# A change to a kernel

A Trainium2 kernel in raw Bass for eight cores. Each change is traced through the code before it is run; then its result is given, and at the end why.

## The reference

~~~python
import jax, jax.numpy as jnp
from jax import lax
import numpy as np
D_MODEL = 1024
BATCH = 8
SEQ = 4096
DEPTH = 1
HEAD_DIM = 128
HEADS_PER_GROUP = 4
DILATED_GROUPS = ((128, 1), (512, 4), (2048, 16))
N_GROUPS = 3
N_ATTN_HEADS = N_GROUPS * HEADS_PER_GROUP
ATTN_WIDTH = N_ATTN_HEADS * HEAD_DIM
ATTN_OUT_WIDTH = HEADS_PER_GROUP * HEAD_DIM
BLOCK = 128
CONV_WIDTH = D_MODEL
CONV_K = 3
D_FF = 4 * D_MODEL
N_MOD = 6
IN_COLS = 3 * ATTN_WIDTH + 3 * CONV_WIDTH + 2 * D_MODEL
EPS = 1e-6
NEG_INF = -1e30
kernel_name = "hybrid_dilated_attn_shortconv_gated_block"
def rmsnorm(x, g):
    xf = x.astype(jnp.float32)
    y = xf * lax.rsqrt(jnp.mean(xf * xf, axis=-1, keepdims=True) + EPS)
    return (y * g.astype(jnp.float32)).astype(x.dtype)
def alibi_slopes(n):
    return 2.0 ** (-8.0 * jnp.arange(1, n + 1, dtype=jnp.float32) / n)
def dilated_window_attention(q, k, v, window, dilation, slopes):
    B, S, H, E = q.shape
    n_win = window // dilation
    span = dilation * BLOCK
    s_pad = -(-S // span) * span
    L = s_pad // dilation
    nb = L // BLOCK
    def to_blocks(t):
        t = jnp.pad(t, ((0, 0), (0, s_pad - S), (0, 0), (0, 0)))
        t = t.reshape(B, L, dilation, H, E).transpose(0, 2, 1, 3, 4)
        return t.reshape(B, dilation, nb, BLOCK, H, E)
    def with_prev(t):
        prev = jnp.concatenate([jnp.zeros_like(t[:, :, :1]), t[:, :, :-1]], axis=2)
        return jnp.concatenate([prev, t], axis=3)
    qb = to_blocks(q)
    kw = with_prev(to_blocks(k))
    vw = with_prev(to_blocks(v))
    scores = jnp.einsum('brnqhe,brnkhe->brnhqk', qb, kw,
                        preferred_element_type=jnp.float32) * (E ** -0.5)
    qi = jnp.arange(BLOCK)[:, None]
    kj = jnp.arange(2 * BLOCK)[None, :]
    delta = BLOCK + qi - kj
    in_window = (delta >= 0) & (delta <= n_win)
    has_key = (jnp.arange(nb)[:, None, None] > 0) | (kj[None] >= BLOCK)
    mask = in_window[None] & has_key
    bias = -slopes[:, None, None] * (delta * dilation).astype(jnp.float32)
    scores = jnp.where(mask[:, None], scores + bias, NEG_INF)
    m = jnp.max(scores, axis=-1, keepdims=True)
    p = jnp.exp(scores - m)
    denom = jnp.sum(p, axis=-1, keepdims=True)
    o = jnp.einsum('brnhqk,brnkhe->brnqhe', p, vw.astype(jnp.float32))
    o = o / jnp.swapaxes(denom, 3, 4)
    lse = (m + jnp.log(denom))[..., 0]
    o = o.reshape(B, dilation, L, H, E).transpose(0, 2, 1, 3, 4).reshape(B, s_pad, H, E)[:, :S]
    lse = lse.transpose(0, 1, 2, 4, 3).reshape(B, dilation, L, H)
    lse = lse.transpose(0, 2, 1, 3).reshape(B, s_pad, H)[:, :S]
    return o, lse
def causal_short_conv(u, w):
    return lax.conv_general_dilated(
        u, w[:, None, :].astype(u.dtype), window_strides=(1,), padding=[(CONV_K - 1, 0)],
        dimension_numbers=('NWC', 'WIO', 'NWC'), feature_group_count=u.shape[-1])
def setup_inputs(seed: int = 0) -> dict:
    key = jax.random.key(seed)
    ks = jax.random.split(key, 16)
    f32 = jnp.float32
    nrm = lambda k, shape, s: jax.random.normal(k, shape, f32) * s
    return {
        "x": jax.random.normal(ks[0], (BATCH, SEQ, D_MODEL), f32),
        "c": jax.random.normal(ks[1], (BATCH, D_MODEL), f32),
        "w_ada": nrm(ks[2], (DEPTH, D_MODEL, N_MOD * D_MODEL), D_MODEL ** -0.5),
        "b_ada": nrm(ks[3], (DEPTH, N_MOD * D_MODEL), 0.01),
        "g_norm_mix": 1.0 + nrm(ks[4], (DEPTH, D_MODEL), 0.02),
        "w_in": nrm(ks[5], (DEPTH, D_MODEL, IN_COLS), D_MODEL ** -0.5),
        "b_gate": nrm(ks[6], (DEPTH, 2 * D_MODEL), 0.01),
        "conv_w": nrm(ks[7], (DEPTH, CONV_K, CONV_WIDTH), CONV_K ** -0.5),
        "w_branch_attn": nrm(ks[8], (DEPTH, ATTN_OUT_WIDTH, D_MODEL), ATTN_OUT_WIDTH ** -0.5),
        "w_branch_conv": nrm(ks[9], (DEPTH, CONV_WIDTH, D_MODEL), CONV_WIDTH ** -0.5),
        "w_out": nrm(ks[10], (DEPTH, D_MODEL, D_MODEL), D_MODEL ** -0.5),
        "g_norm_mlp": 1.0 + nrm(ks[11], (DEPTH, D_MODEL), 0.02),
        "w_mlp_in": nrm(ks[12], (DEPTH, D_MODEL, D_FF), D_MODEL ** -0.5),
        "w_mlp_out": nrm(ks[13], (DEPTH, D_FF, D_MODEL), D_FF ** -0.5),
        "g_norm_final": 1.0 + nrm(ks[14], (D_MODEL,), 0.02),
    }
def reference(x, c, w_ada, b_ada, g_norm_mix, w_in, b_gate, conv_w, w_branch_attn,
              w_branch_conv, w_out, g_norm_mlp, w_mlp_in, w_mlp_out, g_norm_final):
    B, S, D = x.shape
    slopes = alibi_slopes(N_ATTN_HEADS)
    widths = [ATTN_WIDTH] * 3 + [CONV_WIDTH] * 3 + [D_MODEL]
    split_pts = [int(s) for s in np.cumsum(widths)]
    c_act = jax.nn.silu(c)
    for l in range(DEPTH):
        mod = (c_act @ w_ada[l] + b_ada[l])[:, None, :]
        shift1, scale1, gate1, shift2, scale2, gate2 = jnp.split(mod, N_MOD, axis=-1)
        h = rmsnorm(x, g_norm_mix[l]) * (1.0 + scale1) + shift1
        proj = h @ w_in[l]
        q, k, v, cb, cc, cx, g_a, g_b = jnp.split(proj, split_pts, axis=-1)
        q = q.reshape(B, S, N_ATTN_HEADS, HEAD_DIM)
        k = k.reshape(B, S, N_ATTN_HEADS, HEAD_DIM)
        v = v.reshape(B, S, N_ATTN_HEADS, HEAD_DIM)
        outs, lses = [], []
        for gi, (window, dilation) in enumerate(DILATED_GROUPS):
            hs = slice(gi * HEADS_PER_GROUP, (gi + 1) * HEADS_PER_GROUP)
            o_g, lse_g = dilated_window_attention(q[:, :, hs], k[:, :, hs], v[:, :, hs],
                                                  window, dilation, slopes[hs])
            outs.append(o_g)
            lses.append(lse_g)
        w_grp = jax.nn.softmax(jnp.stack(lses), axis=0)
        o_attn = jnp.einsum('gbsh,gbshe->bshe', w_grp, jnp.stack(outs))
        y_attn = o_attn.reshape(B, S, ATTN_OUT_WIDTH).astype(x.dtype) @ w_branch_attn[l]
        u = causal_short_conv(cc * cx, conv_w[l])
        y_conv = (cb * u) @ w_branch_conv[l]
        ba, bb = jnp.split(b_gate[l], 2)
        merged = jax.nn.sigmoid(g_a + ba) * y_attn + jax.nn.sigmoid(g_b + bb) * y_conv
        x = x + gate1 * (merged @ w_out[l])
        h2 = rmsnorm(x, g_norm_mlp[l]) * (1.0 + scale2) + shift2
        x = x + gate2 * (jnp.square(jax.nn.relu(h2 @ w_mlp_in[l])) @ w_mlp_out[l])
    return rmsnorm(x, g_norm_final)
~~~

## The kernel

This version passes the check below. Parts that the changes do not touch are left out, as marked.

~~~python
import numpy as np
import concourse.bass as bass
import concourse.mybir as mybir
from concourse.alu_op_type import AluOpType as ALU
from concourse.bass_utils import run_bass_kernel_spmd
F32 = mybir.dt.float32
BF16 = mybir.dt.bfloat16
AF = mybir.ActivationFunctionType
D = 1024
S = 4096
NT = S // 128
KC = D // 128
DFF = 4096
IN_COLS = 9728
EPS = 1e-6
DIL = (1, 4, 16)
N_HEADS = 12
ENGS = ('pe', 'act', 'dve', 'pool', 'sp')
QSEMS = {'sp': 24, 'pool': 8, 'act': 8}
NEG = -30000.0
ROWB = 207 * 1024
CELL = 64
class Op:
    __slots__ = ('eng', 'fn', 'deps', 'is_dma', 'signal', 'rank', 'sem', 'cnt', 'prev', 'idx')
class Prog:
    def __init__(self):
        self.ops = {e: [] for e in ENGS}
        self.last = {}
        self.users = {}
        self.seen = {}
# ... lines 31 to 56 left out
    def add(self, eng, fn, reads=(), writes=(), rk=(), wk=(), is_dma=False, extra=()):
        op = Op()
        op.eng = eng
        op.fn = fn
        op.is_dma = is_dma
        op.signal = False
        op.rank = 0
        op.sem = None
        op.cnt = 0
        op.prev = None
        op.idx = len(self.ops[eng])
        rc = set(rk)
        for a in reads:
            rc.update(self.cells(a))
        wc = set(wk)
        for a in writes:
            wc.update(self.cells(a))
        deps = {}
        def dep(o):
            if o.is_dma:
                deps[id(o)] = o
            else:
                have = deps.get(o.eng)
                if have is None or have.idx < o.idx:
                    deps[o.eng] = o
        for c in rc | wc:
            w = self.last.get(c)
            if w is not None:
                dep(w)
        for c in wc:
            u = self.users.get(c)
            if u:
                for o in u.values():
                    dep(o)
                self.users[c] = {}
            self.last[c] = op
        me = id(op) if is_dma else eng
        for c in rc - wc:
            u = self.users.get(c)
            if u is None:
                u = self.users[c] = {}
            u[me] = op
        for o in extra:
            dep(o)
        op.deps = list(deps.values())
        self.ops[eng].append(op)
        return op
    def emit(self, nc):
# ... lines 105 to 116 left out
        psem = {e: nc.alloc_semaphore('prog_' + e) for e in ('pe', 'act', 'dve', 'pool')}
        for q in ENGS:
# ... lines 119 to 121 left out
            sems = [nc.alloc_semaphore('dma_%s_%d' % (q, i)) for i in range(n_s)]
            recent = [None] * n_s
            n = 0
            for op in self.ops[q]:
                if op.is_dma:
                    i = n % n_s
                    op.sem = sems[i]
                    op.prev = recent[i]
                    op.cnt = (recent[i].cnt if recent[i] is not None else 0) + 16
                    recent[i] = op
                    n += 1
        prog = self
        def emit_eng(e, E):
            known = {}
            def need(waits, d, pec):
                if d.is_dma:
                    key, val = d.sem, d.cnt
                else:
                    if d.eng == 'pe' and pec:
                        return
                    key, val = psem[d.eng], d.rank
                    assert val > 0
                k = id(key)
                if k not in waits or waits[k][1] < val:
                    waits[k] = (key, val)
            for op in prog.ops[e]:
                waits = {}
                pec = (e == 'pe' and not op.is_dma)
                for d in op.deps:
                    need(waits, d, pec)
                if op.is_dma and op.prev is not None:
                    need(waits, op.prev, False)
                for k, (sem, val) in waits.items():
                    if known.get(k, 0) >= val:
                        continue
                    E.wait_ge(sem, val)
                    known[k] = val
                if op.fn is None:
                    continue
                ins = op.fn(E)
                if op.is_dma:
                    ins.then_inc(op.sem, 16)
                elif op.signal:
                    ins.then_inc(psem[e], 1)
        with nc.Block() as block:
            @block.tensor
            def _(E):
                emit_eng('pe', E)
            @block.scalar
            def _(E):
                emit_eng('act', E)
            @block.vector
            def _(E):
                emit_eng('dve', E)
            @block.gpsimd
            def _(E):
                emit_eng('pool', E)
            @block.sync
            def _(E):
                emit_eng('sp', E)
class Builder:
    def __init__(self):
        nc = self.nc = bass.Bass('TRN2', target_bir_lowering=False)
        self.P = Prog()
        self.big = nc.alloc_sbuf_tensor('big', [128, ROWB // 4], F32)
        self.ps = [nc.alloc_psum_tensor('ps%d' % b, [128, 512], F32) for b in range(8)]
        self.stores = []
        self.bank = 0
    def din(self, name, shape, dt=F32):
        return self.nc.dram_tensor(name, list(shape), dt, kind='ExternalInput').ap()
    def dint(self, name, shape, dt):
        return self.nc.dram_tensor(name, list(shape), dt, kind='Internal').ap()
    def f32(self, kb, n, parts=128):
        o = int(kb * 1024)
        assert o % 64 == 0 and o + 4 * n <= ROWB, (kb, n)
        return self.big[0:parts, o // 4: o // 4 + n]
    def bf16(self, kb, n, parts=128):
        o = int(kb * 1024)
        assert o % 64 == 0 and o + 2 * n <= ROWB, (kb, n)
        return self.big[0:parts, o // 4: o // 4 + n // 2].bitcast(BF16)
    def psf(self, b):
        return self.ps[b][:, :]
    def psb(self, b):
        return self.ps[b][:, :].bitcast(BF16)
    def next_bank(self):
        b = self.bank % 8
        self.bank += 1
        return b
    def mm(self, out, lhsT, rhs, start, stop):
        return self.P.add('pe', lambda E: E.matmul(out, lhsT=lhsT, rhs=rhs, start=start, stop=stop),
                          reads=[lhsT, rhs], writes=[out])
    def tr(self, out, in_, identity):
        return self.P.add('pe', lambda E: E.transpose(out=out, in_=in_, identity=identity),
                          reads=[in_, identity], writes=[out])
    def act(self, out, in_, func, bias=None, scale=None, accum=None):
        kw = {}
        rd = [in_]
        wr = [out]
        if bias is not None:
            kw['bias'] = bias
            rd.append(bias)
        if scale is not None:
            kw['scale'] = scale
            if not isinstance(scale, float):
                rd.append(scale)
        if accum is not None:
            kw['accum_out'] = accum
            wr.append(accum)
        return self.P.add('act', lambda E: E.activation(out=out, in_=in_, func=func, **kw), reads=rd, writes=wr)
    def tt(self, eng, out, a, b, op):
        return self.P.add(eng, lambda E: E.tensor_tensor(out=out, in0=a, in1=b, op=op), reads=[a, b], writes=[out])
    def ts(self, eng, out, a, s1, s2, op0, op1=None):
        rd = [a] + [s for s in (s1, s2) if s is not None and not isinstance(s, float)]
        kw = {} if op1 is None else {'op1': op1}
        return self.P.add(eng, lambda E: E.tensor_scalar(out=out, in0=a, scalar1=s1, scalar2=s2, op0=op0, **kw),
                          reads=rd, writes=[out])
    def stt(self, eng, out, a, s, b, op0, op1):
        rd = [a, b] + ([] if isinstance(s, float) else [s])
        return self.P.add(eng, lambda E: E.scalar_tensor_tensor(out=out, in0=a, scalar=s, in1=b, op0=op0, op1=op1),
                          reads=rd, writes=[out])
    def cp(self, eng, out, a):
        return self.P.add(eng, lambda E: E.tensor_copy(out=out, in_=a), reads=[a], writes=[out])
    def memset(self, eng, out, v):
        return self.P.add(eng, lambda E: E.memset(out, v), writes=[out])
    def dma(self, q, out, in_, rk=(), wk=(), store=False, after=()):
        o = self.P.add(q, lambda E: E.dma_start(out=out, in_=in_), reads=[in_], writes=[out], rk=rk, wk=wk,
                       is_dma=True, extra=after)
        if store:
            self.stores.append(o)
        return o
def front(B, io, C):
    P = B.P
    hT, idb, ones32, modc, onesc = C['hT'], C['idb'], C['ones32'], C['modc'], C['ones32'][:, 0:1]
    ring = [B.f32(68.5 + 8 * i, 2048) for i in range(3)]
    half_ring = [B.f32(k + 4 * i, 1024) for k, m in ((68.5, 6), (108.5, 4)) for i in range(m)]
    accm = B.f32(92.5, 2048)
    wv = [B.bf16(100.5 + 8 * i, 8 * 512).rearrange('p (k n) -> p k n', k=8) for i in range(3)]
    xt = [B.f32(k, D) for k in (124.5, 128.5, 140.5, 144.5, 156.5, 160.5)]
    xn = [B.bf16(172.5 + 2 * i, D) for i in range(4)]
    junk = B.bf16(180.5, D)
    vst = [B.bf16(194.5 + 4 * i, 2048).rearrange('p (j i e) -> p j i e', j=4, i=4) for i in range(3)]
    vlast = [B.bf16(k, 2048).rearrange('p (j i e) -> p j i e', j=4, i=4) for k in (124.5, 128.5, 172.5)]
    id32 = B.f32(206.5, 128)
    n = {'v': 0, 'g': 0}
    def load_x(t):
        if t < 8:
            for i in range(4):
                r = t * 512 + i * 128
                B.dma('sp', xt[(t * 4 + i) % 6], io['x'][r:r + 128, :])
    B.dma('sp', C['c_sb'], io['ccol'])
    B.dma('sp', id32, io['ident'])
    load_x(0)
    def ada_load(p, k):
        B.dma('sp', ring[(p * 8 + k) % 3], io['wa2'][p - 1, k])
    def ada(p, k):
        w, c = ring[(p * 8 + k) % 3], C['cact'][:, k:k + 1]
        if k == 0:
            return B.ts('dve', accm, w, c, None, ALU.mult)
        return B.stt('dve', accm, w, c, accm, ALU.mult, ALU.add)
    def ada_half(h, k):
        B.dma('sp', half_ring[(h * 8 + k) % 10], io['wa1'][h, k])
    def sum_half(h, k):
        hs = slice(h * 1024, (h + 1) * 1024)
        w, c = half_ring[(h * 8 + k) % 10], C['cact'][:, k:k + 1]
        if k == 0:
            return B.ts('dve', accm[:, hs], w, c, None, ALU.mult)
# ... lines 288 to 300 left out
    def stats(t):
        st = C['stat'][t]
        tiles = [xt[(t * 4 + i) % 6] for i in range(4)]
        for i in range(4):
            o = B.act(junk, tiles[i], AF.Square, accum=st[:, i:i + 1])
        B.ts('dve', st[:, 0:4], st[:, 0:4], 1.0 / D, EPS, ALU.mult, ALU.add)
        B.act(st[:, 4:8], st[:, 0:4], AF.Sqrt)
        P.add('dve', lambda E: E.reciprocal(out=st[:, 8:12], in_=st[:, 4:8]), reads=[st[:, 4:8]],
              writes=[st[:, 8:12]])
        for i in range(4):
            B.ts('dve', xn[i], tiles[i], st[:, 8 + i:9 + i], None, ALU.mult)
        return o
    def flip(t, kp):
        b = B.next_bank()
        for kk in range(2):
            k = kp * 2 + kk
            for i in range(4):
                c0 = kk * 512 + i * 128
                B.tr(B.psb(b)[:, c0:c0 + 128], xn[i][:, k * 128:(k + 1) * 128], idb)
        if t == 0:
            B.act(hT[:, t, kp * 2:kp * 2 + 2, :], B.psb(b).rearrange('p (k t) -> p k t', k=2), AF.Copy)
            return
        for kk in range(2):
            k = kp * 2 + kk
            B.act(hT[:, t, k, :], B.psb(b)[:, kk * 512:(kk + 1) * 512], AF.Identity,
                  bias=modc[:, 8 + k:9 + k], scale=modc[:, k:k + 1])
    stats(0)
    for kp in range(4):
        flip(0, kp)
    direct = (2, 5, 7)
    pm = B.psf(B.next_bank())
    def columns(q0, w, rhs):
        for c in range(8):
            B.mm(pm[:, q0 + c:q0 + c + 1], w[:, c * 128:(c + 1) * 128], rhs, True, True)
    for q, (h, k) in enumerate(pieces):
        dst, bias = (modc[:, 8:16], C['bcol'][:, 0:8]) if h == 0 else (modc[:, 0:8], C['bcol'][:, 8:16])
        if k in direct:
# ... lines 338 to 341 left out
            if k == 7:
                B.tt('dve', dst, pm[:, h * 32 + 8:h * 32 + 16], bias, ALU.add)
                for c0 in (h * 32 + 16, h * 32, h * 32 + 24):
                    B.tt('dve', dst, pm[:, c0:c0 + 8], dst, ALU.add)
        else:
            o = sum_half(h, k)
        if q + 10 < 16:
            ada_half(*pieces[q + 10])
        if q == 8:
            C['load_w'](0, after=[o])
            B.dma('pool', wv[0], io['wv'][0], after=[o])
    load_x(1)
    B.stt('dve', modc[:, 0:8], modc[:, 0:8], 1.0, C['gcol'][:, 0:8], ALU.add, ALU.mult)
    for k in range(8):
        B.ts('dve', hT[:, 0, k, :], hT[:, 0, k, :], modc[:, k:k + 1], modc[:, 8 + k:9 + k], ALU.mult, ALU.add)
    def gate_bias(v, col0):
        m0 = 16 if v == 0 else 40
        for k in range(8):
            blk = accm[:, col0 + k * 128:col0 + (k + 1) * 128]
            B.stt('dve', blk, idb, C['bcol'][:, m0 + k:m0 + k + 1], blk, ALU.mult, ALU.add)
    def gate_rows(v, col0, bank):
        for half in range(2):
# ... lines 364 to 368 left out
    def sums(col0, bank):
        b = bank()
        for k in range(8):
            B.mm(B.psf(b)[:, k:k + 1], accm[:, col0 + k * 128:col0 + (k + 1) * 128], onesc, True, True)
        return B.psf(b)[:, 0:8]
    def late_piece(q):
        p, k = 1 + q // 8, q % 8
        def piece(bank):
            ada(p, k)
            if q + 3 < 16:
                ada_load(1 + (q + 3) // 8, (q + 3) % 8)
            if k == 7:
                gate_bias(p - 1, 0 if p == 1 else 1024)
        return piece
    def end_1(bank):
        gate_rows(0, 0, bank)
        B.tt('dve', modc[:, 24:32], sums(1024, bank), C['bcol'][:, 24:32], ALU.add)
    def end_2(bank):
        gate_rows(1, 1024, bank)
# ... lines 388 to 391 left out
    def value(t, g, i):
        b = C['fill_bank']() if t == 7 and g else B.next_bank()
        at = slice(i * 128, (i + 1) * 128) if g == 0 else slice(i, 512, 4)
        for k in range(8):
            B.mm(B.psf(b), hT[:, t, k, at], wv[g][:, k, :], k == 0, k == 7)
        s = vlast[g] if t == 7 else vst[n['g'] % 3]
        src = B.psf(b).rearrange('p (j e) -> p j e', j=4)
        n['v'] += 1
        if n['v'] % 2:
            B.cp('dve', s[:, :, i, :], src)
        else:
            B.act(s[:, :, i, :], src, AF.Copy)
        if i < 3:
            return
        n['g'] += 1
        if g < 2:
            dst = io['vd'][4 * g:4 * g + 4, :, 4 * t:4 * t + 4, :].rearrange('j p i e -> p j (i e)')
            B.dma('sp', dst, s.rearrange('p j i e -> p j (i e)'), wk=[('vd', g, t)])
            return
        for a in range(4):
            c = t // 4 * 16 + a * 4
            dst = io['vd'][8:12, t % 4 * 32:t % 4 * 32 + 32, c:c + 4, :].rearrange('j p i e -> p j (i e)')
            B.dma('sp', dst, s[a:128:4].rearrange('p j i e -> p j (i e)'), wk=[('vd', 2, t, a)])
    work = [(0, -1), (0, 0), (1, -1), (1, 0), (0, 1), (1, 1), (0, 2), (1, 2)]
    work += [(t, g) for t in range(2, 8) for g in range(-1, 3)]
    for t, g in work:
        if g < 0:
            for u in C['qk'](0, t):
                u(B.next_bank)
            if t >= 2:
                B.dma('sp', io['hTd'][t], hT[:, t], wk=[('hTd', t)])
            if t == 2:
                C['load_bias'](0)
                C['load_bias'](1)
            if t == 3:
                C['load_w'](1, after=[P.ops['pe'][-1]])
            if t == 0:
                o = stats(1)
                load_x(2)
                for p in (1, 2):
                    B.dma('pool', wv[p], io['wv'][p], after=[o])
            continue
        for i in range(4):
            value(t, g, i)
            if t >= 1 and g == 1 and i == 0 and t < 7:
                stats(t + 1)
                load_x(t + 2)
            if t >= 1 and g == 2 and t < 7:
                flip(t + 1, i)
            if t >= 1 and (g == 0 and i == 1 or t % 2 == 0 and g == 1 and i == 2):
                late.pop(0)(B.next_bank)
        if g == 0:
            C['load_v0'](t)
        if t == 0 and g == 0:
            for kp in range(4):
                flip(1, kp)
            for q in range(3):
                ada_load(1, q)
        if t == 7 and g == 1:
            C['scores'](0)
            C['scores'](1)
class Attention:
    def __init__(self, B, io, C):
        self.B, self.io, self.C = B, io, C
        self.acc = B.f32(100.5, 2 * S).rearrange('p (c t) -> p c t', c=2)
        self.q = [B.bf16(132.5, S), B.bf16(140.5, S)]
        self.k = [B.bf16(148.5, S), B.bf16(156.5, S)]
        self.v = [B.bf16(164.5 + 8 * i, S).rearrange('p (b e) -> p b e', b=32) for i in range(2)]
        self.w = [B.bf16(182.5 + 4 * i, 8 * 256).rearrange('p (k m n) -> p k m n', k=8, m=2) for i in range(2)]
        self.bias = [B.f32(190.5 + 2 * i, 512) for i in range(2)]
        self.sb = [B.f32(194.5 + 2 * i, 512) for i in range(3)]
        self.p = [B.bf16(200.5 + i, 512) for i in range(3)]
        self.psum = [B.bf16(205.5 + i / 2, 256).rearrange('p (b q) -> p b q', b=2) for i in range(3)]
        self.heads = [(j, g) for j in range(4) for g in (0, 2, 1)]
        self.fill = 0
        self.sums, self.inv = [], []
# ... lines 468 to 470 left out
    def load_w(self, hi, after=()):
# ... lines 472 to 476 left out
    def load_v0(self, t):
        self.B.dma('sp', self.v[0][:, 4 * t:4 * t + 4, :], self.io['vd'][0][:, 4 * t:4 * t + 4, :], rk=[('vd', 0, t)])
    def load_v(self, hi):
        j, g = self.heads[hi]
        rk = [('vd', g, t) for t in range(8)] if g < 2 else [('vd', 2, t, a) for t in range(8) for a in range(4)]
        self.B.dma('sp', self.v[hi % 2], self.io['vd'][4 * g + j], rk=rk)
    def qk(self, hi, t, kdve=lambda t: False):
        B = self.B
# ... lines 485 to 507 left out
    def scores(self, step):
        B = self.B
# ... lines 510 to 527 left out
    def pv(self, step):
        B = self.B
# ... lines 530 to 550 left out
        st = r + d * 128 * m
# ... lines 552 to 557 left out
    def finalize(self):
        B = self.B
# ... lines 560 to 569 left out
    def run(self, last_fill, load_next):
# ... lines 571 to 573 left out
        for step in range(192):
# ... lines 575 to 584 left out
            if step == 0 or (pm == 14 and hi < 11):
                H = 1 if step == 0 else hi + 2
# ... lines 587 to 613 left out
class Tail:
    def __init__(self, B, io, C):
        self.B, self.io, self.C = B, io, C
        self.wc = [B.bf16(k, 8 * 384).rearrange('p (k m n) -> p k m n', k=8, m=3) for k in (180.5, 20.5, 26.5)]
        self.hc = [B.bf16(4.5 + 8 * i, 8 * 512).rearrange('p (k t) -> p k t', k=8) for i in range(2)]
        self.yT = B.bf16(40.5, 8 * 512).rearrange('p (k t) -> p k t', k=8)
        self.ccs = [B.f32(k, 512) for k in (48.5, 203.5)]
        self.ub = [B.f32(50.5 + 2 * i, 512) for i in range(2)]
        self.tb = [B.f32(60.5 + 2 * i, 512) for i in range(2)]
        self.z = [B.f32(54.5 + 2.0625 * i, 514) for i in range(2)]
        g0 = (132.5, 148.5, 164.5)
        self.wg = [B.bf16(k, 28 * 128).rearrange('p (k n) -> p k n', k=28) for k in g0]
        self.wo = B.bf16(100.5, 8 * D).rearrange('p (k n) -> p k n', k=8)
        self.mrg = B.bf16(116.5, 8 * 512).rearrange('p (k t) -> p k t', k=8)
        self.h2s = B.bf16(124.5, 8 * 512).rearrange('p (k t) -> p k t', k=8)
        self.xt = [B.f32(k, D) for k in (139.5, 143.5, 155.5, 159.5)]
        self.xn = [B.bf16(171.5 + 2 * i, D) for i in range(4)]
        self.sa = [B.f32(32.5 + 2 * i, 512) for i in range(2)]
        self.sb = [B.f32(186.5 + 2 * i, 512) for i in range(2)]
        self.tm = [B.f32(36.5 + 2 * i, 512) for i in range(2)]
        self.g1b = B.f32(190.5, D)
        self.junk = B.bf16(196.5, D)
        at = (58.625, 20.5, 48.5, 4.5, 12.5, 40.5, 28.5, 180.5)
        self.w1 = [B.bf16(k, 8 * 512).rearrange('p (k n) -> p k n', k=8) for k in at]
        at = (100.5, 108.5, 116.5, 124.5, 132.5, 140.5, 148.5, 156.5)
        self.w2 = [B.bf16(k, 4 * D).rearrange('p (a n) -> p a n', a=4) for k in at]
        self.fT = B.bf16(68.5, 32 * 512).rearrange('p (j t) -> p j t', j=32)
        self.h2 = [B.bf16(k, 8 * 512).rearrange('p (k t) -> p k t', k=8) for k in (199.0, 164.5)]
        self.xo = [B.f32(172.5 + 4 * i, D) for i in range(2)]
        self.gfb = B.f32(36.5, D)
        self.g2b = B.f32(190.5, D)
        self.rl = [B.f32(k, 512) for k in (56.5, 188.5)]
        self.n = {'conv': 0, 'gate': 0, 'tm': 0, 'st': 0, 'rl': 0, 'cl': 0, 'gl': 0, 'cast': 4}
        self.carry = C['carry']
    def load_conv(self):
        i = self.n['cl']
        if i >= 64:
            return
        self.n['cl'] += 1
        self.B.dma('sp', self.wc[i % 3], self.io['wcb'][i % 8], rk=[('wcb', i % 8)])
    def load_gate(self):
        i = self.n['gl']
        if i >= 64:
            return
        self.n['gl'] += 1
        self.B.dma('sp', self.wg[i % 3], self.io['wgb'][i % 8], rk=[('wgb', i % 8)])
    def load_h(self, t):
        if 2 <= t < 8:
            self.B.dma('sp', self.hc[t % 2], self.io['hTd'][t], rk=[('hTd', t)])
    def load_x(self, t, i):
        r = t * 512 + i * 128
        self.B.dma('sp', self.xt[i], self.io['x'][r:r + 128, :])
    def cast_next(self):
        k = self.n['cast']
        if k < 8:
            self.n['cast'] += 1
            self.B.dma('pool', self.io['w2b'][k], self.io['w2'][k], wk=[('w2b', k)])
    def load_w1(self, j):
        self.B.dma('pool', self.w1[j], self.io['w1'][j])
    def load_w2(self, j):
        self.B.dma('sp', self.w2[j], self.io['w2b'][j], rk=[('w2b', j)])
    def conv_units(self, t):
        B, C = self.B, self.C
# ... lines 677 to 725 left out
    def gate(self, t, f):
        B, C = self.B, self.C
        w = self.wg[self.n['gate'] % 3]
        s = self.n['gate'] % 2
        self.n['gate'] += 1
        h = self.hc[t % 2]
        ts = slice(t * 512, (t + 1) * 512)
        for k0, bias, dst in ((12, C['bgate'][:, f:f + 1], self.sa[s]), (20, C['bgate'][:, 8 + f:9 + f], self.sb[s])):
            b = B.next_bank()
            for k in range(8):
                B.mm(B.psf(b), w[:, k0 + k, :], h[:, k, :], k == 0, k == 7)
            B.act(dst, B.psf(b), AF.Sigmoid, bias=bias)
        b = B.next_bank()
        for k in range(4):
            B.mm(B.psf(b), w[:, k, :], C['oT'][:, k, ts], k == 0, k == 3)
        B.tt('dve', self.tm[s], B.psf(b), self.sa[s], ALU.mult)
        b = B.next_bank()
        for k in range(8):
            B.mm(B.psf(b), w[:, 4 + k, :], self.yT[:, k, :], k == 0, k == 7)
        B.tt('dve', self.sb[s], B.psf(b), self.sb[s], ALU.mult)
        B.tt('pool', self.mrg[:, f, :], self.tm[s], self.sb[s], ALU.add)
        self.load_gate()
    def square(self, src, col):
        self.B.act(self.junk, src, AF.Square, accum=col)
    def rstd(self, st, n):
        B = self.B
        B.ts('dve', st[:, 0:n], st[:, 0:n], 1.0 / D, EPS, ALU.mult, ALU.add)
        B.act(st[:, 4:4 + n], st[:, 0:n], AF.Sqrt)
        B.P.add('dve', lambda E: E.reciprocal(out=st[:, 8:8 + n], in_=st[:, 4:4 + n]),
                reads=[st[:, 4:4 + n]], writes=[st[:, 8:8 + n]])
        return st[:, 8:8 + n]
    def next_stat(self):
        st = self.C['stat'][self.n['st'] % 32]
        self.n['st'] += 1
        return st
    def out(self, t, i):
        B = self.B
        x = self.xt[i]
        for half in range(2):
            hs = slice(half * 512, (half + 1) * 512)
            b = B.next_bank()
            for f in range(8):
                B.mm(B.psf(b), self.mrg[:, f, i * 128:(i + 1) * 128], self.wo[:, f, hs], f == 0, f == 7)
            tm = self.tm[self.n['tm'] % 2]
            self.n['tm'] += 1
            B.tt('dve', tm, B.psf(b), self.g1b[:, hs], ALU.mult)
            B.tt('dve', x[:, hs], tm, x[:, hs], ALU.add)
        r = t * 512 + i * 128
        B.dma('sp', self.io['x1s'][r:r + 128, :], x, wk=[('x1s', t, i)])
        if i == 0:
            self.sums = self.next_stat()
        self.square(x, self.sums[:, i:i + 1])
        if i == 3:
            rs = self.rstd(self.sums, 4)
            for n in range(4):
                B.ts('dve', self.xn[n], self.xt[n], rs[:, n:n + 1], None, ALU.mult)
    def flip(self, t):
        B, C = self.B, self.C
        for kp in range(4):
            b = B.next_bank()
            for kk in range(2):
                k = kp * 2 + kk
                for i in range(4):
                    c0 = kk * 512 + i * 128
                    B.tr(B.psb(b)[:, c0:c0 + 128], self.xn[i][:, k * 128:(k + 1) * 128], C['idb'])
            for kk in range(2):
                k = kp * 2 + kk
                B.act(self.h2s[:, k, :], B.psb(b)[:, kk * 512:(kk + 1) * 512], AF.Identity,
                      bias=C['modc'][:, 24 + k:25 + k], scale=C['modc'][:, 16 + k:17 + k])
        B.dma('sp', self.io['h2d'][t], self.h2s, wk=[('h2d', t)])
    def load_h2(self, t):
        if t < 8:
            self.B.dma('sp', self.h2[t % 2], self.io['h2d'][t], rk=[('h2d', t)])
    def mlp_in(self, t, j):
        B = self.B
        b = B.next_bank()
        for k in range(8):
            B.mm(B.psf(b), self.w1[j // 4][:, k, (j % 4) * 128:(j % 4 + 1) * 128], self.h2[t % 2][:, k, :],
                 k == 0, k == 7)
        rl = self.rl[self.n['rl'] % 2]
        self.n['rl'] += 1
        B.act(rl, B.psf(b), AF.Relu)
        B.tt('dve', self.fT[:, j, :], B.psf(b), rl, ALU.mult)
# ... lines 809 to 812 left out
    def mlp_out(self, t, i):
        B = self.B
        q = t * 4 + i
        x = self.xo[q % 2]
        st = self.next_stat()
        parts = ((0, 512), (512, 512)) if q < 31 else ((0, 512), (512, 256), (768, 256))
        for n, (c0, w) in enumerate(parts):
            hs = slice(c0, c0 + w)
            b = B.next_bank()
            for j in range(32):
                B.mm(B.psf(b)[:, 0:w], self.fT[:, j, i * 128:(i + 1) * 128], self.w2[j // 4][:, j % 4, hs],
                     j == 0, j == 31)
            tm = self.rl[self.n['rl'] % 2][:, 0:w]
            self.n['rl'] += 1
            B.tt('dve', tm, B.psf(b)[:, 0:w], self.g2b[:, hs], ALU.mult)
            B.tt('dve', x[:, hs], tm, x[:, hs], ALU.add)
            if q == 31:
                B.act(self.junk[:, 0:w], x[:, hs], AF.Square, accum=st[:, n:n + 1])
                if n == 0:
                    B.tt('pool', x[:, hs], x[:, hs], self.gfb[:, hs], ALU.mult)
                if n == 1:
                    B.tt('dve', st[:, 0:1], st[:, 0:1], st[:, 1:2], ALU.add)
                    B.ts('dve', st[:, 0:1], st[:, 0:1], 1.0 / D, EPS, ALU.mult, ALU.add)
        if q < 31:
            self.square(x, st[:, 0:1])
            rs = self.rstd(st, 1)
            B.stt('dve', x, x, rs, self.gfb, ALU.mult, ALU.mult)
            B.dma('sp', self.io['out'][q * 128:(q + 1) * 128, :], x, store=True)
        else:
            B.ts('dve', st[:, 3:4], st[:, 2:3], 1.0 / D, st[:, 0:1], ALU.mult, ALU.add)
            B.act(st[:, 4:5], st[:, 3:4], AF.Sqrt)
            rs = st[:, 8:9]
            B.P.add('dve', lambda E: E.reciprocal(out=rs, in_=st[:, 4:5]), reads=[st[:, 4:5]], writes=[rs])
            for n in range(2):
                hs = slice(n * 512, (n + 1) * 512)
                if n == 0:
                    B.act(x[:, hs], x[:, hs], AF.Copy, scale=rs)
                else:
                    B.stt('dve', x[:, hs], x[:, hs], rs, self.gfb[:, hs], ALU.mult, ALU.mult)
                B.dma('sp', self.io['out'][q * 128:(q + 1) * 128, hs], x[:, hs], store=True)
        self.load_xo(q + 2)
# ... lines 854 to 857 left out
    def run(self):
        B, io = self.B, self.io
# ... lines 860 to 864 left out
        for t in range(1, 8):
            for q, u in enumerate(self.conv_units(t)):
                u(B.next_bank)
                if q % 6 == 2:
                    self.load_x(t - 1, q // 6)
            if t == 7:
                self.load_h2(0)
            for i in range(4):
                self.out(t - 1, i)
            if t < 7:
                self.load_h(t + 1)
            for f in range(8):
                self.gate(t, f)
                if f == 1:
                    self.flip(t - 1)
                if f == 3 and t < 6:
                    self.cast_next()
                elif f == 3 and t == 6:
                    self.load_w1(0)
                elif t == 7 and f in (0, 3, 6):
                    self.load_w1(f // 3 + 1)
                if t == 7 and f >= 4:
                    self.load_x(7, f - 4)
        for j in (4, 5, 6, 7):
            self.load_w1(j)
        for j in range(4):
            self.mlp_in(0, j)
        for i in range(4):
            self.out(7, i)
        for j in range(4, 8):
            self.mlp_in(0, j)
        self.flip(7)
        for j in range(8):
            self.load_w2(j)
        B.dma('sp', self.g2b, io['gbd'][1], rk=[('gbd', 1, 0), ('gbd', 1, 1)])
        B.dma('sp', self.gfb, io['gvec'][0:1, :].partition_broadcast(128))
        self.load_xo(0)
        self.load_xo(1)
        for j in range(8, 32):
            self.mlp_in(0, j)
        for t in range(8):
            self.load_h2(t + 1)
            if t:
                for j in range(32):
                    self.mlp_in(t, j)
            for i in range(4):
                self.mlp_out(t, i)
def build_program():
    B = Builder()
    io = {}
    for name, shape in (('x', [S, D]), ('ccol', [128, 8]), ('wa1', [2, 8, 128, D]), ('wa2', [2, 8, 128, 2 * D]),
                        ('gvec', [1, D]), ('bcol', [128, 48]), ('gcol', [128, 24]), ('bgate', [128, 16]),
                        ('convw', [128, 24]), ('wqk', [12, 128, 8, 2, 128]), ('wv', [3, 128, 8, 512]),
                        ('wcv', [8, 128, 8, 3, 128]), ('wgt', [8, 128, 28, 128]), ('wo', [128, 8, D]),
                        ('w1', [8, 128, 8, 512]), ('w2', [8, 128, 4, D]), ('abias', [N_HEADS, 128, 512]),
                        ('ident', [128, 128])):
        io[name] = B.din(name, shape)
    io['out'] = B.nc.dram_tensor('out', [S, D], F32, kind='ExternalOutput').ap()
    for name, shape, dt in (('x1s', [S, D], F32), ('gbd', [2, 128, D], F32), ('w2b', [8, 128, 4, D], BF16), ('vd', [12, 128, 32, 128], BF16), ('hTd', [8, 128, 8, 512], BF16),
                            ('h2d', [8, 128, 8, 512], BF16), ('wcb', [8, 128, 8, 3, 128], BF16),
                            ('wgb', [8, 128, 28, 128], BF16)):
        io[name] = B.dint(name, shape, dt)
    C = {}
    C['idb'] = B.bf16(0, 128)
    C['onesb'] = B.bf16(0.25, 128)
    C['ones32'] = B.f32(0.5, 128)
    C['modc'] = B.f32(1, 32)
    C['bgate'] = B.f32(1.125, 16)
    C['convw'] = B.f32(1.1875, 24)
# ... lines 934 to 942 left out
    pre = []
    def cast(out, in_, wk):
        pre.append(lambda: B.dma('pool', out, in_, wk=wk))
    for c in range(8):
# ... lines 947 to 972 left out
        prev = np.where(dprev <= 128, -c * dprev, NEG)
# ... lines 974 to 979 left out
def make_in_maps(inputs, cores):
# ... lines 981 to 985 left out
    def rows(w):
        return w.reshape(w.shape[0] // 128, 128, w.shape[1]).transpose(1, 0, 2)
    def cut(w, n):
        return [w[:, i:i + n] for i in range(0, w.shape[1], n)]
    q, k, v, cb, cc, cx, ga, gb = np.split(w_in, [1536, 3072, 4608, 5632, 6656, 7680, 8704], axis=1)
# ... lines 991 to 1018 left out
_CACHE = {}
# ... lines 1020 to 1028 left out
~~~

## The check

Each version is built for the chip and then run in the instruction-level simulator with its race detector on. The run must end, and the outputs must be finite and agree with the reference within bounds. A version can fail by a data race, a semaphore race, a deadlock, NaN or inf, wrong values, a read of memory that it has not written, or a refusal by the build. The simulator fills memory that was never written with NaN and refuses most reads of bytes that still belong to an earlier tile.

## Change 1, to the kernel above

~~~diff
--- before.py
+++ after.py
@@ -21,7 +21,7 @@
 ROWB = 207 * 1024
 CELL = 64
 class Op:
-    __slots__ = ('eng', 'fn', 'deps', 'is_dma', 'signal', 'rank', 'sem', 'cnt', 'prev', 'idx')
+    __slots__ = ('eng', 'fn', 'deps', 'is_dma', 'signal', 'rank', 'sem', 'cnt', 'prev', 'idx', 'parts')
 class Prog:
     def __init__(self):
         self.ops = {e: [] for e in ENGS}
@@ -64,6 +64,7 @@
         op.sem = None
         op.cnt = 0
         op.prev = None
+        op.parts = 1
         op.idx = len(self.ops[eng])
         rc = set(rk)
         for a in reads:
@@ -127,7 +128,7 @@
                     i = n % n_s
                     op.sem = sems[i]
                     op.prev = recent[i]
-                    op.cnt = (recent[i].cnt if recent[i] is not None else 0) + 16
+                    op.cnt = (recent[i].cnt if recent[i] is not None else 0) + 16 * op.parts
                     recent[i] = op
                     n += 1
         prog = self
@@ -160,7 +161,8 @@
                     continue
                 ins = op.fn(E)
                 if op.is_dma:
-                    ins.then_inc(op.sem, 16)
+                    for one in (ins if op.parts > 1 else (ins,)):
+                        one.then_inc(op.sem, 16)
                 elif op.signal:
                     ins.then_inc(psem[e], 1)
         with nc.Block() as block:
@@ -179,6 +181,10 @@
             @block.sync
             def _(E):
                 emit_eng('sp', E)
+def cut(a, n, m):
+    return a.rearrange('p (n m d) -> p n m d', n=n, m=m)
+def spread(a, n, m):
+    return a.rearrange('p (n m d) -> p m n d', n=n, m=m)
 class Builder:
     def __init__(self):
         nc = self.nc = bass.Bass('TRN2', target_bir_lowering=False)
@@ -213,6 +219,8 @@
     def tr(self, out, in_, identity):
         return self.P.add('pe', lambda E: E.transpose(out=out, in_=in_, identity=identity),
                           reads=[in_, identity], writes=[out])
+    def blocks(self, out, in_):
+        return self.P.add('dve', lambda E: E.transpose(out=out, in_=in_), reads=[in_], writes=[out])
     def act(self, out, in_, func, bias=None, scale=None, accum=None):
         kw = {}
         rd = [in_]
@@ -243,6 +251,10 @@
         return self.P.add(eng, lambda E: E.tensor_copy(out=out, in_=a), reads=[a], writes=[out])
     def memset(self, eng, out, v):
         return self.P.add(eng, lambda E: E.memset(out, v), writes=[out])
+    def quads(self, out, src, rk):
+        o = self.P.add('sp', lambda E: [E.dma_start(out=out[q * 32:q * 32 + 32], in_=src[q]) for q in range(4)],
+                       writes=[out], rk=rk, is_dma=True)
+        o.parts = 4
     def dma(self, q, out, in_, rk=(), wk=(), store=False, after=()):
         o = self.P.add(q, lambda E: E.dma_start(out=out, in_=in_), reads=[in_], writes=[out], rk=rk, wk=wk,
                        is_dma=True, extra=after)
@@ -252,7 +264,8 @@
 def front(B, io, C):
     P = B.P
     hT, idb, ones32, modc, onesc = C['hT'], C['idb'], C['ones32'], C['modc'], C['ones32'][:, 0:1]
-    ring = [B.f32(68.5 + 8 * i, 2048) for i in range(3)]
+    ring = [B.f32(68.5 + 8 * i, 2048) for i in range(2)]
+    raw = B.bf16(84.5, 16 * 256).rearrange('p (a n) -> p a n', a=16)
     half_ring = [B.f32(k + 4 * i, 1024) for k, m in ((68.5, 6), (108.5, 4)) for i in range(m)]
     accm = B.f32(92.5, 2048)
     wv = [B.bf16(100.5 + 8 * i, 8 * 512).rearrange('p (k n) -> p k n', k=8) for i in range(3)]
@@ -263,18 +276,19 @@
     vlast = [B.bf16(k, 2048).rearrange('p (j i e) -> p j i e', j=4, i=4) for k in (124.5, 128.5, 172.5)]
     id32 = B.f32(206.5, 128)
     n = {'v': 0, 'g': 0}
-    def load_x(t):
-        if t < 8:
-            for i in range(4):
-                r = t * 512 + i * 128
-                B.dma('sp', xt[(t * 4 + i) % 6], io['x'][r:r + 128, :])
+    def load_tile(q):
+        if q < 32:
+            B.dma('sp', xt[q % 6], io['x'][q * 128:(q + 1) * 128, :])
+    def load_x(q0, n):
+        for q in range(q0, q0 + n):
+            load_tile(q)
     B.dma('sp', C['c_sb'], io['ccol'])
     B.dma('sp', id32, io['ident'])
-    load_x(0)
+    load_x(0, 4)
     def ada_load(p, k):
-        B.dma('sp', ring[(p * 8 + k) % 3], io['wa2'][p - 1, k])
+        B.dma('sp', ring[(p * 8 + k) % 2], io['wa2'][p - 1, k])
     def ada(p, k):
-        w, c = ring[(p * 8 + k) % 3], C['cact'][:, k:k + 1]
+        w, c = ring[(p * 8 + k) % 2], C['cact'][:, k:k + 1]
         if k == 0:
             return B.ts('dve', accm, w, c, None, ALU.mult)
         return B.stt('dve', accm, w, c, accm, ALU.mult, ALU.add)
@@ -307,9 +321,22 @@
         B.act(st[:, 4:8], st[:, 0:4], AF.Sqrt)
         P.add('dve', lambda E: E.reciprocal(out=st[:, 8:12], in_=st[:, 4:8]), reads=[st[:, 4:8]],
               writes=[st[:, 8:12]])
-        for i in range(4):
-            B.ts('dve', xn[i], tiles[i], st[:, 8 + i:9 + i], None, ALU.mult)
+        if t < 2:
+            for i in range(4):
+                B.ts('dve', xn[i], tiles[i], st[:, 8 + i:9 + i], None, ALU.mult)
         return o
+    def turn(t, i):
+        a, y = xn[i % 2], xn[2 + i % 2]
+        B.ts('dve', spread(a, 4, 8), cut(xt[(t * 4 + i) % 6], 8, 4), C['stat'][t][:, 8 + i:9 + i], None, ALU.mult)
+        B.blocks(y, a)
+        B.dma('sp', io['xnd'][t][i * 128:(i + 1) * 128], y, wk=[('xnd', t, i)])
+        load_tile(t * 4 + i + 6)
+        if i == 3:
+            src = io['xnd'][t].rearrange('(a d) (q n) -> q d a n', a=16, q=4)
+            B.quads(raw, src, [('xnd', t, i) for i in range(4)])
+    def shift(t, k):
+        B.act(hT[:, t, k, :].rearrange('p (a t) -> p a t', a=16), raw[:, :, k * 32:k * 32 + 32], AF.Identity,
+              bias=modc[:, 8 + k:9 + k], scale=modc[:, k:k + 1])
     def flip(t, kp):
         b = B.next_bank()
         for kk in range(2):
@@ -350,7 +377,7 @@
         if q == 8:
             C['load_w'](0, after=[o])
             B.dma('pool', wv[0], io['wv'][0], after=[o])
-    load_x(1)
+    load_x(4, 4)
     B.stt('dve', modc[:, 0:8], modc[:, 0:8], 1.0, C['gcol'][:, 0:8], ALU.add, ALU.mult)
     for k in range(8):
         B.ts('dve', hT[:, 0, k, :], hT[:, 0, k, :], modc[:, k:k + 1], modc[:, 8 + k:9 + k], ALU.mult, ALU.add)
@@ -375,8 +402,8 @@
         p, k = 1 + q // 8, q % 8
         def piece(bank):
             ada(p, k)
-            if q + 3 < 16:
-                ada_load(1 + (q + 3) // 8, (q + 3) % 8)
+            if q + 2 < 16:
+                ada_load(1 + (q + 2) // 8, (q + 2) % 8)
             if k == 7:
                 gate_bias(p - 1, 0 if p == 1 else 1024)
         return piece
@@ -425,19 +452,23 @@
                 C['load_bias'](1)
             if t == 3:
                 C['load_w'](1, after=[P.ops['pe'][-1]])
+            if t >= 2 and t < 7:
+                stats(t + 1)
             if t == 0:
                 o = stats(1)
-                load_x(2)
+                load_x(8, 6)
                 for p in (1, 2):
                     B.dma('pool', wv[p], io['wv'][p], after=[o])
             continue
         for i in range(4):
             value(t, g, i)
-            if t >= 1 and g == 1 and i == 0 and t < 7:
-                stats(t + 1)
-                load_x(t + 2)
+            if t == 0 and g == 1 and i == 0:
+                stats(2)
+            if t >= 1 and g == (1 if t == 1 else 0) and t < 7:
+                turn(t + 1, i)
             if t >= 1 and g == 2 and t < 7:
-                flip(t + 1, i)
+                shift(t + 1, 2 * i)
+                shift(t + 1, 2 * i + 1)
             if t >= 1 and (g == 0 and i == 1 or t % 2 == 0 and g == 1 and i == 2):
                 late.pop(0)(B.next_bank)
         if g == 0:
@@ -445,7 +476,7 @@
         if t == 0 and g == 0:
             for kp in range(4):
                 flip(1, kp)
-            for q in range(3):
+            for q in range(2):
                 ada_load(1, q)
         if t == 7 and g == 1:
             C['scores'](0)
@@ -625,7 +656,8 @@
         self.wg = [B.bf16(k, 28 * 128).rearrange('p (k n) -> p k n', k=28) for k in g0]
         self.wo = B.bf16(100.5, 8 * D).rearrange('p (k n) -> p k n', k=8)
         self.mrg = B.bf16(116.5, 8 * 512).rearrange('p (k t) -> p k t', k=8)
-        self.h2s = B.bf16(124.5, 8 * 512).rearrange('p (k t) -> p k t', k=8)
+        self.h2s = [B.bf16(124.5 + 2 * i, D) for i in range(4)]
+        self.raw = [B.bf16(k, 8 * 256).rearrange('p (a n) -> p a n', a=8) for k in (180.5, 194.5)]
         self.xt = [B.f32(k, D) for k in (139.5, 143.5, 155.5, 159.5)]
         self.xn = [B.bf16(171.5 + 2 * i, D) for i in range(4)]
         self.sa = [B.f32(32.5 + 2 * i, 512) for i in range(2)]
@@ -643,6 +675,7 @@
         self.gfb = B.f32(36.5, D)
         self.g2b = B.f32(190.5, D)
         self.rl = [B.f32(k, 512) for k in (56.5, 188.5)]
+        self.junks = [B.bf16(k, D) for k in (56.5, 188.5)]
         self.n = {'conv': 0, 'gate': 0, 'tm': 0, 'st': 0, 'rl': 0, 'cl': 0, 'gl': 0, 'cast': 4}
         self.carry = C['carry']
     def load_conv(self):
@@ -745,8 +778,12 @@
         B.tt('dve', self.sb[s], B.psf(b), self.sb[s], ALU.mult)
         B.tt('pool', self.mrg[:, f, :], self.tm[s], self.sb[s], ALU.add)
         self.load_gate()
-    def square(self, src, col):
-        self.B.act(self.junk, src, AF.Square, accum=col)
+    def square(self, src, col, mlp=False):
+        out = self.junk
+        if mlp:
+            out = self.junks[self.n['rl'] % 2]
+            self.n['rl'] += 1
+        self.B.act(out[:, 0:src.shape[1]], src, AF.Square, accum=col)
     def rstd(self, st, n):
         B = self.B
         B.ts('dve', st[:, 0:n], st[:, 0:n], 1.0 / D, EPS, ALU.mult, ALU.add)
@@ -778,24 +815,22 @@
         if i == 3:
             rs = self.rstd(self.sums, 4)
             for n in range(4):
-                B.ts('dve', self.xn[n], self.xt[n], rs[:, n:n + 1], None, ALU.mult)
-    def flip(self, t):
-        B, C = self.B, self.C
-        for kp in range(4):
-            b = B.next_bank()
-            for kk in range(2):
-                k = kp * 2 + kk
-                for i in range(4):
-                    c0 = kk * 512 + i * 128
-                    B.tr(B.psb(b)[:, c0:c0 + 128], self.xn[i][:, k * 128:(k + 1) * 128], C['idb'])
-            for kk in range(2):
-                k = kp * 2 + kk
-                B.act(self.h2s[:, k, :], B.psb(b)[:, kk * 512:(kk + 1) * 512], AF.Identity,
-                      bias=C['modc'][:, 24 + k:25 + k], scale=C['modc'][:, 16 + k:17 + k])
-        B.dma('sp', self.io['h2d'][t], self.h2s, wk=[('h2d', t)])
-    def load_h2(self, t):
+                B.ts('dve', spread(self.xn[n], 4, 8), cut(self.xt[n], 8, 4), rs[:, n:n + 1], None, ALU.mult)
+    def turn(self, t, i):
+        B = self.B
+        B.blocks(self.h2s[i], self.xn[i])
+        B.dma('sp', self.io['h2d'][t][i * 128:(i + 1) * 128], self.h2s[i], wk=[('h2d', t, i)])
+    def load_h2(self, t, half):
         if t < 8:
-            self.B.dma('sp', self.h2[t % 2], self.io['h2d'][t], rk=[('h2d', t)])
+            src = self.io['h2d'][t].rearrange('(a d) (q n) -> q d a n', a=16, q=4)
+            self.B.quads(self.raw[t > 0], src[:, :, half * 8:half * 8 + 8],
+                         [('h2d', t, i) for i in range(half * 2, half * 2 + 2)])
+    def shift(self, t, half, k):
+        C = self.C
+        if t < 8:
+            dst = self.h2[t % 2][:, k, half * 256:half * 256 + 256].rearrange('p (a t) -> p a t', a=8)
+            self.B.act(dst, self.raw[t > 0][:, :, k * 32:k * 32 + 32], AF.Identity,
+                       bias=C['modc'][:, 24 + k:25 + k], scale=C['modc'][:, 16 + k:17 + k])
     def mlp_in(self, t, j):
         B = self.B
         b = B.next_bank()
@@ -827,14 +862,14 @@
             B.tt('dve', tm, B.psf(b)[:, 0:w], self.g2b[:, hs], ALU.mult)
             B.tt('dve', x[:, hs], tm, x[:, hs], ALU.add)
             if q == 31:
-                B.act(self.junk[:, 0:w], x[:, hs], AF.Square, accum=st[:, n:n + 1])
+                self.square(x[:, hs], st[:, n:n + 1], True)
                 if n == 0:
                     B.tt('pool', x[:, hs], x[:, hs], self.gfb[:, hs], ALU.mult)
                 if n == 1:
                     B.tt('dve', st[:, 0:1], st[:, 0:1], st[:, 1:2], ALU.add)
                     B.ts('dve', st[:, 0:1], st[:, 0:1], 1.0 / D, EPS, ALU.mult, ALU.add)
         if q < 31:
-            self.square(x, st[:, 0:1])
+            self.square(x, st[:, 0:1], True)
             rs = self.rstd(st, 1)
             B.stt('dve', x, x, rs, self.gfb, ALU.mult, ALU.mult)
             B.dma('sp', self.io['out'][q * 128:(q + 1) * 128, :], x, store=True)
@@ -868,7 +903,7 @@
                 if q % 6 == 2:
                     self.load_x(t - 1, q // 6)
             if t == 7:
-                self.load_h2(0)
+                self.load_h2(0, 0)
             for i in range(4):
                 self.out(t - 1, i)
             if t < 7:
@@ -876,7 +911,13 @@
             for f in range(8):
                 self.gate(t, f)
                 if f == 1:
-                    self.flip(t - 1)
+                    for i in range(4):
+                        self.turn(t - 1, i)
+                if t == 7:
+                    for k in range(2 * (f % 4), 2 * (f % 4) + 2):
+                        self.shift(0, f // 4, k)
+                    if f == 3:
+                        self.load_h2(0, 1)
                 if f == 3 and t < 6:
                     self.cast_next()
                 elif f == 3 and t == 6:
@@ -893,7 +934,8 @@
             self.out(7, i)
         for j in range(4, 8):
             self.mlp_in(0, j)
-        self.flip(7)
+        for i in range(4):
+            self.turn(7, i)
         for j in range(8):
             self.load_w2(j)
         B.dma('sp', self.g2b, io['gbd'][1], rk=[('gbd', 1, 0), ('gbd', 1, 1)])
@@ -903,12 +945,15 @@
         for j in range(8, 32):
             self.mlp_in(0, j)
         for t in range(8):
-            self.load_h2(t + 1)
             if t:
                 for j in range(32):
                     self.mlp_in(t, j)
             for i in range(4):
+                if i % 2 == 0:
+                    self.load_h2(t + 1, i // 2)
                 self.mlp_out(t, i)
+                for k in range(4 * (i % 2), 4 * (i % 2) + 4):
+                    self.shift(t + 1, i // 2, k)
 def build_program():
     B = Builder()
     io = {}
@@ -920,8 +965,8 @@
                         ('ident', [128, 128])):
         io[name] = B.din(name, shape)
     io['out'] = B.nc.dram_tensor('out', [S, D], F32, kind='ExternalOutput').ap()
-    for name, shape, dt in (('x1s', [S, D], F32), ('gbd', [2, 128, D], F32), ('w2b', [8, 128, 4, D], BF16), ('vd', [12, 128, 32, 128], BF16), ('hTd', [8, 128, 8, 512], BF16),
-                            ('h2d', [8, 128, 8, 512], BF16), ('wcb', [8, 128, 8, 3, 128], BF16),
+    for name, shape, dt in (('x1s', [S, D], F32), ('gbd', [2, 128, D], F32), ('w2b', [8, 128, 4, D], BF16), ('vd', [12, 128, 32, 128], BF16), ('hTd', [8, 128, 8, 512], BF16), ('xnd', [8, 512, D], BF16),
+                            ('h2d', [8, 512, D], BF16), ('wcb', [8, 128, 8, 3, 128], BF16),
                             ('wgb', [8, 128, 28, 128], BF16)):
         io[name] = B.dint(name, shape, dt)
     C = {}
~~~

### Trace

1. Hunks in order.
   - `Op` gains `parts`. The count per DMA op becomes `16 * op.parts`, and the emitter increments once for each returned instruction.
   - New helpers are `cut`, `spread`, `blocks` (a DVE transpose) and `quads` (four DMAs on sp under one op).
   - `front`: `ring` goes from 3 slots to 2 (68.5, 76.5 KB), and `raw` takes 84.5 to 92.5. x loads go per tile, and `xn` is computed in `stats` only for t < 2. `turn` and `shift` replace `flip` for t of 2 to 7, through DRAM `xnd`.
   - `Tail`: `h2s` becomes four 2 KB tiles, `raw` sits at 180.5 and 194.5, and `junks` at 56.5 and 188.5. `turn`/`load_h2`/`shift` replace `flip`, and `h2d` becomes `[8, 512, D]`.
   - The run loops and DRAM declarations follow.

2. Can a wait pass before all four quad DMAs land? `op.cnt` is the previous count plus 64, and each part does `then_inc(op.sem, 16)`. With a previous count of 48, the target is 112, and 112 needs all four full increments. The Trainium skill, "DMA: Bandwidth & Descriptors", warns that intermediate counts on a shared semaphore prove nothing. No wait names 64, 80 or 96, because only `op.cnt` values are waited on. The next DMA on that semaphore first takes `need(waits, op.prev, False)`, so no other op's increments mix in. The parts write partitions 0-31, 32-63, 64-95 and 96-127, which are disjoint.

3. `quads` passes no `reads`; who orders its DRAM source? `turn` writes rows with `wk=[('xnd', t, i)]`, and `quads` takes `rk` for i of 0 to 3. `self.last` returns the four store DMAs and each is waited on. Each `xnd[t]` is written once, so no write after a read exists. The SBUF side is `writes=[out]` over the whole of `raw`.

4. Is the layout right? `spread(a, 4, 8)` has shape [128, m=8, n=4, 32] at column n*256+m*32+d. `cut(x, 8, 4)` has shape [128, 8, 4, 32] at column n*128+m*32+d. So a[p, q*256+k*32+d] = x[p, k*128+q*32+d].
   - The skill page on VectorE says its transpose works on independent 32×32 blocks and lands in SBUF. Hence y[P*32+d, q*256+k*32+s] = a[P*32+s, q*256+k*32+d].
   - Stored at row i*128+P*32+d, the row splits as a=4i+P and d.
   - `src[q]` is [32, 16, 256], and `raw[q*32+d, a, k*32+s]` is feature k*128+q*32+d of token a*32+s.
   - `shift` copies [128, 16, 32] into `hT[:, t, k, a*32+s]`. Middle check: token 200 is i=1, P=2, s=8, a=6, and 6*32+8 = 200. The indices agree.

5. Operand legality. The scaled write has a partition dim plus three free dims, float32 in and bf16 out, all in SBUF, with a [128, 1] scalar. The transpose is bf16 to bf16 with 128 and 1024 both multiples of 32. Partitions come from dim 0 in every engine operand. `raw[q*32:...]` puts partitions first in the DMA too, and its last dim is contiguous (512 bytes). Nothing is refused on these counts.

6. Do x tiles arrive before use, and survive until used? Slots are q % 6.
   - `load_x(0, 4)` fills slots 0-3. `load_x(4, 4)` fills 4, 5, 0, 1 after `stats(0)`. After `stats(1)`, `load_x(8, 6)` puts tiles 8 to 13 in slots 2, 3, 4, 5, 0, 1.
   - `stats(2)` runs at (0, g=1, i=0) on tiles 8-11. `turn(2, i)` at (1, 1) reads tile 8+i, then loads tile 14+i into that same slot.
   - `stats(3)` at (2, -1) needs tiles 12-15. Tiles 12 and 13 came with the six, 14 and 15 from `turn(2, 0)` and `turn(2, 1)`.
   - `stats(7)` needs 28-31. Tiles 28 and 29 come from `turn(5, 2)` and `turn(5, 3)`, 30 and 31 from `turn(6, 0)` and `turn(6, 1)`. Tile 32 is stopped by `if q < 32`.

7. Could `turn` overwrite `xn` that `flip(1)` still needs? `flip(1, kp)` is issued at (0, 0); the first `turn` comes at (1, 1). `stats(2)` skips `xn` through `if t < 2`. Within `turn`, a reuse of slot i%2 is ordered by the cells.

8. `raw` at 84.5 versus old users: 16*256*2 = 8192 bytes, ending at 92.5 where `accm` starts. `half_ring` entries 4 and 5 are there, but the pieces end before (0, -1). For t=2, the quads fill at (2, 0) for hT 3, and `shift(3, ...)` drains it at (2, 2), before `turn(4, 3)` at (3, 0).

9. Two-slot ring: loads (1,0) and (1,1) go to slots 0 and 1. Piece q reads slot q%2, then loads q+2 there: q=0 loads 2, q=6 loads p=2, k=0, q=13 loads 15, q=14 loads none. `gate_rows` is partly left out, and no printed line uses `ring[2]`.

10. Tail, first token tile. `load_h2(0, 0)` follows `conv_units(7)`. `raw[0]` (180.5-184.5) overlaps `wc[0]`, whose last load is i=63, capped by `if i >= 64`. With eight features per t, that weight belongs to t=7, although `conv_units` is left out. `shift(0, 0, k)` runs k = 0,1 / 2,3 / 4,5 / 6,7 at f=0 to 3, after which f=3 loads half 1. f=4 to 7 drain it. `load_w1(7)` over 180.5 comes after the loop. `h2[0]` is complete before `mlp_in(0, 0)`.

11. MLP loop. `raw[1]` spans 194.5-198.5, between `g2b`'s end at 194.5 and `h2[0]` at 199.0. It overlaps `junk` (196.5), but every later square passes `True`, and `out(7, 3)` precedes. At t=0, half 0 is loaded, k=0-3 shift after i=0 and k=4-7 after i=1, then half 1. The target `h2[1]` is not read until `mlp_in(1, 0)`. At t=7 both `load_h2` and `shift` stop on `if t < 8`. `turn(7)` stores `h2d[7]` before the loop.

12. `junks` share bytes with `rl` and rotate on the same counter. `tm` is consumed by the add before its slot returns, and for q=31 the width is `src.shape[1]` = w. `h2s[3]` ends at 132.5, as the old buffer did. `load_w2(3)` follows the stores in program order, so the cells make it wait.

13. Bank rotation: the front loses 6*4 = 24 `next_bank` calls, a multiple of 8, so the later bank sequence is unchanged. In the tail a flip stood only between finished gate units.

14. Weighing. No printed line gives a fault. The riskiest new access is the four-part load of `raw` from rows stored moments before. It is closed by `rk` over all row keys and by `16 * op.parts`. The residue is the unseen `cells` on the permuted `spread` view and the builder's treatment of the wide DVE transpose. The forecast is a pass.

Verdict before the run: it passes the check (chance of passing: 85 in 100).

### Result

The version passed the check. It also gave the right result on a Trainium2 chip.

## Why change 1 passed

A near version produced NaN or inf:

~~~text
NonfiniteError: big has 2077 nonfinite elements, 12.677001953125%
~~~

From that version to this one (the hunks that bear on the fault; 8 others are left out):

~~~diff
--- before.py
+++ after.py
@@ -671,4 +676,5 @@
         self.g2b = B.f32(190.5, D)
         self.rl = [B.f32(k, 512) for k in (56.5, 188.5)]
+        self.junks = [B.bf16(k, D) for k in (56.5, 188.5)]
         self.n = {'conv': 0, 'gate': 0, 'tm': 0, 'st': 0, 'rl': 0, 'cl': 0, 'gl': 0, 'cast': 4}
         self.carry = C['carry']
@@ -773,6 +779,10 @@
         B.tt('pool', self.mrg[:, f, :], self.tm[s], self.sb[s], ALU.add)
         self.load_gate()
-    def square(self, src, col):
-        self.B.act(self.junk, src, AF.Square, accum=col)
+    def square(self, src, col, mlp=False):
+        out = self.junk
+        if mlp:
+            out = self.junks[self.n['rl'] % 2]
+            self.n['rl'] += 1
+        self.B.act(out[:, 0:src.shape[1]], src, AF.Square, accum=col)
     def rstd(self, st, n):
         B = self.B
@@ -861,5 +870,5 @@
                     B.ts('dve', st[:, 0:1], st[:, 0:1], 1.0 / D, EPS, ALU.mult, ALU.add)
         if q < 31:
-            self.square(x, st[:, 0:1])
+            self.square(x, st[:, 0:1], True)
             rs = self.rstd(st, 1)
             B.stt('dve', x, x, rs, self.gfb, ALU.mult, ALU.mult)
~~~

The easiest place to break is `self.raw[1]`. It starts at 194.5 KB and holds 8*256 bf16 values, 4096 bytes, so it ends at 198.5. `self.junk` fills 196.5 to 198.5: the groups a = 4 to 7 of `raw[1]`.

The MLP loop calls `load_h2(t + 1, i // 2)`, then `mlp_out(t, i)`, and only then `shift`. In the near version, `self.square(x, st[:, 0:1])` inside `mlp_out` overwrote that half of the loaded activations with squares of x. The cells order these accesses with waits, so the race detector has nothing to report. Half of the next tile's h2 then came from x squared; `mlp_in` squared it again and `mlp_out` added it into x, roughly a fourth power per tile, until it overflowed.

The message fits: 2077 of 16384 is 12.677001953125%, and 16384 is 128 by 128, the size of the `fT` operand in `mlp_out`. That this operand is the one reported is likely; the message does not name it.

Here `square(..., True)` writes `self.junks`, 2 KB at 56.5 or 188.5, the bytes of `rl`, on the same counter. They end at 58.5 and 190.5, clear of `raw[1]`. The deciding rule, that live buffers must not share bytes, comes from the code.

The trace in hindsight. The forecast was right. Step 11 decided it: it set `raw[1]` against `junk` at 196.5 and closed the overlap with the squares that pass `True`; step 12 checked the replacement buffers. Step 14 ranked the four-part load as riskiest instead.

Step 13 is false: "a flip stood only between finished gate units". The removed `self.flip(7)` stood after `mlp_in(0, 7)` and before the `load_w2` loop.

Steps 7 and 12 lean on `cells`, step 9 on `gate_rows` and step 10 on `conv_units`, whose bodies are left out wholly or in part. The pass settles step 14's doubts, the permuted `spread` view and the wide DVE transpose, for this version; the chip result was reported right as well.

To carry over. When a change puts a load early and its reader after other work, check that no scratch output written in between, even one whose values are discarded, shares the loaded buffer's bytes.
